# A change to a kernel

A Trainium2 kernel in Tile. Each change is traced through the code before it is run; then its result is given, and at the end why.

## The inputs

From the reference program:

~~~python
D_MODEL = 2048
BATCH = 1
SEQ = 512
DEPTH = 2
PLE_DIM = 256
EPS = 1e-6
MIX = D_MODEL
CHUNK = 128
A_HEAD = 128
A_WIDTH = MIX // 4
A_HEADS = A_WIDTH // A_HEAD
B_GROUP = 128
B_WIDTH = MIX // 4
B_GROUPS = B_WIDTH // B_GROUP
CONV_W = 3
C_WIDTH = MIX - A_WIDTH - B_WIDTH
C_V = 128
C_HEADS = C_WIDTH // C_V
C_NOPE = 128
C_ROPE = 64
KV_RANK = 512
ROPE_BASE = 10000.0
Q_BLOCK = 128
IN_SPLITS = (A_WIDTH, A_WIDTH, A_WIDTH,
             B_WIDTH, B_WIDTH, B_WIDTH, B_WIDTH,
             C_HEADS * (C_NOPE + C_ROPE), KV_RANK, C_ROPE, C_WIDTH)
IN_WIDTH = 3 * A_WIDTH + 4 * B_WIDTH + C_HEADS * (C_NOPE + C_ROPE) + KV_RANK + C_ROPE + C_WIDTH
kernel_name = 'hybrid_sgu_shortconv_mla_encoder'
_drawn_inputs = setup_inputs
def setup_inputs(seed: int = 0) -> dict:
    key = jax.random.key(seed)
    ks = jax.random.split(key, 24)
    f32 = jnp.float32
    def nrm(k, shape, scale):
        return jax.random.normal(k, shape, f32) * scale
    def gain(k, shape):
        return 1.0 + 0.01 * jax.random.normal(k, shape, f32)
    return {
        'x': jax.random.normal(ks[0], (BATCH, SEQ, D_MODEL), f32),
        'p': jax.random.normal(ks[1], (DEPTH, BATCH, SEQ, PLE_DIM), f32),
        'positions': jnp.broadcast_to(jnp.arange(SEQ, dtype=jnp.int32), (BATCH, SEQ)),
        'attn_norm': gain(ks[2], (DEPTH, D_MODEL)),
        'w_in': nrm(ks[3], (DEPTH, D_MODEL, IN_WIDTH), D_MODEL ** -0.5),
        'sgu_norm': gain(ks[4], (DEPTH, A_HEADS, A_HEAD)),
        'w_spatial': nrm(ks[5], (DEPTH, A_HEADS, CHUNK, CHUNK), CHUNK ** -0.5),
        'b_spatial': gain(ks[6], (DEPTH, A_HEADS, CHUNK)),
        'conv_w': nrm(ks[7], (DEPTH, CONV_W, B_WIDTH), CONV_W ** -0.5),
        'conv_b': nrm(ks[8], (DEPTH, B_WIDTH), 0.01),
        'kv_norm': gain(ks[9], (DEPTH, KV_RANK)),
        'w_ukv': nrm(ks[10], (DEPTH, KV_RANK, C_HEADS * (C_NOPE + C_V)), KV_RANK ** -0.5),
        'q_nope_norm': gain(ks[11], (DEPTH, C_NOPE)),
        'q_rope_norm': gain(ks[12], (DEPTH, C_ROPE)),
        'k_nope_norm': gain(ks[13], (DEPTH, C_NOPE)),
        'k_rope_norm': gain(ks[14], (DEPTH, C_ROPE)),
        'out_norm': gain(ks[15], (DEPTH, MIX)),
        'w_out': nrm(ks[16], (DEPTH, MIX, D_MODEL), MIX ** -0.5),
        'ple_norm': gain(ks[17], (DEPTH, D_MODEL)),
        'w_ple_gate': nrm(ks[18], (DEPTH, D_MODEL, D_MODEL), D_MODEL ** -0.5),
        'w_ple_proj': nrm(ks[19], (DEPTH, PLE_DIM, D_MODEL), PLE_DIM ** -0.5),
    }
def setup_inputs(seed=0):
    import zlib
    import numpy as np
    out = dict(_drawn_inputs(seed))
    spreads = {}
    factors = {'attn_norm': 3.048,
     'sgu_norm': 23.067,
     'b_spatial': 23.205,
     'conv_b': 8.0,
     'kv_norm': 5.831,
     'q_nope_norm': 8.0,
     'q_rope_norm': 8.0,
     'k_nope_norm': 8.0,
     'k_rope_norm': 8.0,
     'out_norm': 5.685,
     'ple_norm': 64.0}
    for name, (base, spread) in spreads.items():
        noise = np.random.default_rng([zlib.crc32(name.encode()), seed]).standard_normal(out[name].shape)
        drawn = base * np.exp(spread * noise) if base else spread * noise
        out[name] = __import__('jax').numpy.asarray(drawn.astype(out[name].dtype))
    for name, factor in factors.items():
        out[name] = (out[name] * factor).astype(out[name].dtype)
    return out
~~~

## The kernel

This version passes the check below. Parts that the changes do not touch are left out, as marked.

~~~python
import math
from contextlib import ExitStack
import numpy as np
import concourse.bass as bass
import concourse.tile as tile
from concourse import mybir
from concourse.masks import make_identity
from concourse._compat import with_exitstack
F32 = mybir.dt.float32
F32R = mybir.dt.float32r
I32 = mybir.dt.int32
AF = mybir.ActivationFunctionType
ALU = mybir.AluOpType
AX = mybir.AxisListType
P = 128
S = 512
NT = S // P
D = 2048
KD = D // P
DEPTH = 2
HEADS = 8
NPAIR = HEADS // 2
NOPE, ROPE, VD = 128, 64, 128
HALF = ROPE // 2
RANK = 512
KR = RANK // P
KP = 2
EPS = 1e-6
SCALE = (NOPE + ROPE) ** -0.5
OFF_U, OFF_V, OFF_ZA = 0, 512, 1024
OFF_B, OFF_C, OFF_H, OFF_ZB = 1536, 2048, 2560, 3072
OFF_Q = 3584
OFF_KV = OFF_Q + HEADS * (NOPE + ROPE)
OFF_KR = OFF_KV + RANK
OFF_ZC = OFF_KR + ROPE
G512 = [OFF_ZA, OFF_U, OFF_ZB, OFF_C, OFF_H, OFF_B, OFF_ZC, OFF_ZC + 512]
I_ZA, I_U, I_ZB, I_C, I_H, I_B, I_ZC0, I_ZC1 = range(8)
FQ = 2 * (NOPE + ROPE)
FK = FQ + HALF
C_ATTN, C_PLE, C_OUT, C_KVN, C_QN, C_KN, C_CW, C_CB, C_BS = 0, 16, 32, 48, 52, 53, 54, 66, 70
NCOL = 74
R_SGU, R_QR, R_KR = 0, 512, 576
NROW = 640
INV_FREQ = [
# ... lines 45 to 53 left out
TURNS = {2.0 ** 16: 0.37835047045272496, 2.0 ** 2: 0.6366197723675814}
NU = 60
ST, FN = (2, 2, 2, 1, 1), (1, 1, 0, 1, 0)
def _chunks(value, bits, n):
    out, rest = [], value
    for i in range(1, n + 1):
        step = 2.0 ** (-bits * i)
        c = math.floor(rest / step) * step
        out.append(c)
        rest -= c
    return out, rest
@with_exitstack
def trunk(ctx, tc, xT, pT, pos, freq, pars, rows, wsp, wckv, wv, w512, wq0, wq, wkv, wout, wgate, wple, outT):
    nc = tc.nc
    v, a, g, pe, sync = nc.vector, nc.scalar, nc.gpsimd, nc.tensor, nc.sync
    cst = ctx.enter_context(tc.tile_pool(name="cst", bufs=1))
    lay = ctx.enter_context(tc.tile_pool(name="lay", bufs=1))
    sml = ctx.enter_context(tc.tile_pool(name="sml", bufs=4))
    wst = ctx.enter_context(tc.tile_pool(name="wst", bufs=3))
    tmp = ctx.enter_context(tc.tile_pool(name="tmp", bufs=2))
    big = ctx.enter_context(tc.tile_pool(name="big", bufs=NU))
    psp = ctx.enter_context(tc.tile_pool(name="psp", bufs=8, space=bass.MemoryType.PSUM))
    drp = ctx.enter_context(tc.tile_pool(name="drp", bufs=1, space=bass.MemoryType.DRAM))
    cnt = [0]
    def nm(s):
        cnt[0] += 1
        return f"{s}{cnt[0]}"
    def U(s, dt=F32):
        return big.tile([P, S], dt, tag="u", name=nm(s))
    def T(s, tag, dt=F32):
        return tmp.tile([P, S], dt, tag=tag, name=nm(s), bufs=2)
    BANKS = {"mm": 2, "s": 3, "o": 1, "tr": 2}
    def bank(tag="tr"):
        return psp.tile([P, S], F32, tag=tag, name=nm(tag), bufs=BANKS[tag])
    def small(n, s="sm"):
        return sml.tile([P, n], F32, tag=f"{s}{n}", name=nm(s))
    W2, HS = 2 * S, S // 2
    ident = cst.tile([P, P], F32, name="ident")
    make_identity(nc, ident)
    ones = cst.tile([P, P], F32, name="ones")
    g.memset(ones, 1.0)
    mhalf = cst.tile([P, 32], F32, name="mhalf")
    g.memset(mhalf, -0.5)
    par = cst.tile([P, DEPTH * NCOL], F32, name="par")
    sync.dma_start(par, pars)
    warm = cst.tile([P, 1], F32, name="warm")
    a.activation(out=warm, in_=ones[:, 0:1], func=AF.Square)
    hdram = drp.tile([KD, P, S], F32, name="hdram")
    ydram = drp.tile([8, P, S], F32, name="ydram")
    mdram = drp.tile([KD, P, S], F32, name="mdram")
    def split(src, gain=None, hi=None, lo=None):
        if gain is None:
            a.copy(hi, src)
            v.tensor_tensor(out=lo, in0=src, in1=hi.bitcast(F32), op=ALU.subtract)
        else:
            a.activation(out=hi, in_=src, func=AF.Copy, scale=gain)
            v.scalar_tensor_tensor(out=lo, in0=src, scalar=gain, in1=hi.bitcast(F32),
                                   op0=ALU.mult, op1=ALU.subtract)
    def splitU(src, gain=None):
        hi, lo = U("hi", F32R), U("lo", F32R)
        split(src, gain, hi, lo)
        return hi, lo
    def wtile(s, tag, dt=F32):
        return wst.tile([P, W2], dt, tag=tag, name=nm(s), bufs={"R": 4, "raw": 4, "whi": 3, "wlo": 3}[tag])
    def parts(raw, n, tags=("whi", "wlo")):
        hi, lo = wtile("whi", tags[0], F32R), wtile("wlo", tags[1], F32R)
        split(raw[:, :n], None, hi[:, :n], lo[:, :n])
        return hi, lo
    def weight(load, n=2 * S, tags=("whi", "wlo")):
        raw = wtile("raw", "raw")
        load(raw)
        return parts(raw, n, tags)
    def kview(w, i, n, ft):
        return w.rearrange("p (f i c) -> p f i c", f=4, i=2)[:, :, i, :] if ft else w[:, i * n:(i + 1) * n]
    def like(ps, ft):
        return ps.rearrange("p (f c) -> p f c", f=4) if ft else ps
    def mm3(out, lh, ll, rh, rl, start, stop, **kw):
        pe.matmul(out, lh, rh, start=start, stop=False, **kw)
        pe.matmul(out, lh, rl, start=False, stop=False, **kw)
        pe.matmul(out, ll, rh, start=False, stop=stop, **kw)
    def ftload(w, u):
        return lambda raw: sync.dma_start(raw.rearrange("p (q c) -> p q c", q=2),
                                          w[2 * u:2 * u + 2].rearrange("q p c -> p q c"))
    class Stat:
        def __init__(self):
            self.acc = None
        def add(self, src):
            if self.acc is None:
                self.acc = tmp.tile([P, S], F32, tag="acc", name=nm("acc"), bufs=1)
                a.activation(out=self.acc, in_=src, func=AF.Square)
            else:
                sq = T("sq", "e2")
                a.activation(out=sq, in_=src, func=AF.Square)
                v.tensor_tensor(out=self.acc, in0=self.acc, in1=sq, op=ALU.add)
        def mean(self, n, eps=EPS):
            ps = bank()
            for t in range(NT):
                pe.matmul(ps[:, t:t + 1], self.acc[:, t * P:(t + 1) * P], ones[:, 0:1], start=True, stop=True)
            m = small(NT, "mean")
            v.tensor_scalar(out=m, in0=ps[:, 0:NT], scalar1=1.0 / n, scalar2=eps, op0=ALU.mult, op1=ALU.add)
            return m
    def rpow(m, n, out=None):
        r = small(n, "rs") if out is None else out
        g.tensor_tensor(out=r, in0=m, in1=mhalf[:, 0:n], op=ALU.pow)
        return r
    def rroot(m, n, count):
        g.tensor_scalar(out=m, in0=m, scalar1=1.0 / count, scalar2=EPS, op0=ALU.mult, op1=ALU.add)
        return rpow(m, n)
    def tokrow(r):
        d = T("diag", "e1")
        v.tensor_tensor(out=blocks(d), in0=ident.unsqueeze(1).to_broadcast([P, NT, P]),
                        in1=r.unsqueeze(2).to_broadcast([P, NT, P]), op=ALU.mult)
        ps = bank()
        pe.matmul(ps, ones, d, start=True, stop=True)
        rt = lay.tile([P, S], F32, tag="rT", name=nm("rT"), bufs=2)
        a.copy(rt, ps)
        return rt
    def blocks(t, n=4):
        return t.rearrange("p (b c) -> p b c", b=n)
    def scaled(x, r, n):
        x3 = blocks(x, n)
        v.tensor_tensor(out=x3, in0=x3, in1=r.unsqueeze(2).to_broadcast(list(x3.shape)), op=ALU.mult)
    def tables(res):
        W = NT * HALF
        pi = cst.tile([P, NT], I32, name="pi")
        g.dma_start(pi, pos)
        fr = cst.tile([P, HALF], F32, name="fr")
# ... lines 181 to 183 left out
        def w(s):
            return tmp.tile([P, W], F32, tag="rp", name=nm(s), bufs=4)
        def rnd(src, unit, s):
            m = 1.5 * 2.0 ** 23 * unit
            r = w(s)
            v.tensor_scalar(out=r, in0=src, scalar1=m, scalar2=None, op0=ALU.add)
            v.tensor_scalar(out=r, in0=r, scalar1=m, scalar2=None, op0=ALU.subtract)
            return r
# ... lines 192 to 228 left out
        sin = cst.tile([P, W], F32, name="sin")
# ... lines 230 to 233 left out
        cos = cst.tile([P, W], F32, name="cos")
        a.activation(out=cos, in_=ab, func=AF.Sin)
        res.extend((cos, sin))
    def rope_gains(row, cos, sin, scale, s):
        out = []
        for t, half in ((cos, 0), (sin, 1), (cos, 1), (sin, 0)):
            if isinstance(s, str):
                o = lay.tile([P, NT, HALF], F32, tag=f"{s}{len(out)}", name=nm(s))
# ... lines 242 to 249 left out
    def rope(x, tabs, nh, outs):
        c1, s2, c2, s1 = tabs
        def b(t):
            return t.unsqueeze(2).to_broadcast([P, NT, nh, HALF])
        x1, x2 = x[:, :, :, 0:HALF], x[:, :, :, HALF:ROPE]
        for lo, (xa, ta, xb, tb, op) in ((0, (x1, c1, x2, s2, ALU.subtract)), (HALF, (x2, c2, x1, s1, ALU.add))):
            m1 = tmp.tile([P, NT, nh, HALF], F32, tag="rp", name=nm("rp"), bufs=4)
            m2 = tmp.tile([P, NT, nh, HALF], F32, tag="rp", name=nm("rp"), bufs=4)
# ... lines 258 to 263 left out
    def transpose4(src):
        ps = bank()
        for t in range(NT):
            pe.transpose(ps[:, t * P:(t + 1) * P], src(t), ident)
        return ps
    col = lambda i, c: par[:, i * NCOL + c:i * NCOL + c + 1]
    class Operand:
        def __init__(self):
            self.x11, self.x21, self.x2, self.sa, self.sb = {}, {}, {}, {}, {}
        def put(self, k, src, gain):
            if k < KD // 2:
                for d, o in ((self.x11, 0), (self.x21, HS)):
                    t = U("xp", F32R)
                    split(src[:, o:o + HS], gain, t[:, 0:HS], t[:, HS:S])
                    d[k] = t
            else:
                self.x2[k - KD // 2] = splitU(src, gain)
        def plain(self, k, t):
            if k < KD // 2:
                x, o = (self.x11[k], t * P) if t < 2 else (self.x21[k], (t - 2) * P)
                return x[:, o:o + P], x[:, HS + o:HS + o + P]
            h, l = self.x2[k - KD // 2]
            return h[:, t * P:(t + 1) * P], l[:, t * P:(t + 1) * P]
        def combine(self, j, src, L):
# ... lines 288 to 298 left out
            self.sa[j], self.sb[j] = splitU(xa), splitU(xb)
        def get(self, name, k, t):
            o = t * P
            if name == "A11":
                x = self.x11[k]
                return x[:, o:o + P], x[:, HS + o:HS + o + P]
            d, off = {"A12": (self.x2, 0), "A22": (self.x2, HS), "S2": (self.sa, 0), "S3": (self.sa, HS),
                      "S4": (self.sb, 0), "S1": (self.sb, HS)}[name]
            h, l = d[k]
            return h[:, off + o:off + o + P], l[:, off + o:off + o + P]
    st = Stat()
    X = Operand()
    def load0(k):
        t = T("x", "e7")
        a.dma_start(t, xT[k])
        X.put(k, t, col(0, C_ATTN + k))
        st.add(t)
    trig = []
    for L in range(DEPTH):
        C = lambda c: col(L, c)
        row = lay.tile([P, NROW - R_QR], F32, tag="row", name=nm("row"))
        g.dma_start(row, rows[L, R_QR:].partition_broadcast(P))
        src = xT if L == 0 else hdram
        def ft(gi):
            def load(kk, raw):
                o = slice(kk % 2 * HS, (kk % 2 + 1) * HS)
                sync.dma_start(raw.rearrange("p (f c) -> p f c", f=4),
                               w512[L, gi, :, kk // 2, :, o].rearrange("f p c -> p f c"))
            return load, True
        def rowsof(*pieces):
            n = sum(p[2] for p in pieces)
            def load(kk, raw):
                d = raw[:, :2 * n].rearrange("p (i c) -> p i c", i=2)
                at = 0
                for w, o, c in pieces:
                    sync.dma_start(d[:, :, at:at + c], w[2 * kk:2 * kk + 2, :, o:o + c].rearrange("i p c -> p i c"))
                    at += c
            return load, False
        def spill(s):
            return drp.tile([NT, P, S], F32, name=nm(s))
        def fetch(dst, sp, c):
            g.dma_start(dst.rearrange("p (t c) -> p t c", t=NT), sp[:, :, c].rearrange("t p c -> p t c"))
        pb = {("c", t): bank(tg) for t, tg in zip(range(NT), ("mm", "mm", "tr", "tr"))}
        pb.update({("h", t): bank(tg) for t, tg in zip(range(NT), ("s", "s", "s", "o"))})
        blk = {"c": I_C, "h": I_H}
        def first(b):
            raw = wtile("raw", "raw")
            hi, lo = wtile("whi", "whi", F32R), wtile("wlo", "wlo", F32R)
            for i in range(2):
                sync.dma_start(kview(raw, i, S, True),
                               w512[L, blk[b], :, 0, :, i * P:(i + 1) * P].rearrange("f p c -> p f c"))
                split(*(kview(x, i, S, True) for x in (raw,)), None, kview(hi, i, S, True), kview(lo, i, S, True))
            return hi, lo
# ... lines 352 to 371 left out
        rN = lay.tile([P, NT], F32, tag="rN", name=nm("rN"))
        rpow(st.mean(D), NT, rN)
        rM = lay.tile([P, NT], F32, tag="rM", name=nm("rM"))
# ... lines 375 to 377 left out
        chd = spill("chd")
# ... lines 379 to 382 left out
        SLOTS = [("mm", "mm"), ("s", "s"), ("s", "o")]
        turn = [0]
        def pair(b0, b1, n, out, step):
# ... lines 386 to 389 left out
            def product(bk, name, w, kk, first=False):
                wh, wl = w
                for i in range(2):
                    for t in range(2):
                        ah, al = X.get(name, 2 * kk + i, t)
                        mm3(like(bk[t][:, :n], ftl), ah, al, kview(wh, i, n, ftl), kview(wl, i, n, ftl),
                            first and kk + i == 0, kk == KK - 1 and i == 1, skip_group_check=True)
                step()
            def pr(raw):
                return parts(raw, n2)
            def load(ld, kk, tag="raw"):
                raw = wtile("raw", tag)
                ld(kk, raw)
                return raw
            def add(x, y):
                v.tensor_tensor(out=x[:, :n2], in0=x[:, :n2], in1=y[:, :n2], op=ALU.add)
            def copied(bk, tag, r, o):
                cp = [T("ev", tag)[:, :n] for _ in range(2)]
                for t in range(2):
                    a.activation(out=cp[t], in_=bk[t][:, :n], func=AF.Copy, scale=r[:, o + t:o + t + 1])
                return cp
            def plus(cp, bk, r, o):
                for t in range(2):
                    v.scalar_tensor_tensor(out=cp[t], in0=bk[t][:, :n], scalar=r[:, o + t:o + t + 1], in1=cp[t],
                                           op0=ALU.mult, op1=ALU.add)
            bx = [bank(t) for t in tx]
            R = []
            bw = None
            for kk in range(KK):
                R.append(load(ld0, kk, "R"))
                raw = load(ld1, kk)
                product(bx, "A11", pr(R[kk]), kk, True)
                add(R[kk], raw)
                if kk == 1:
                    bw = [bank(t) for t in tw]
                if kk:
                    product(bw, "S1", pr(R[kk - 1]), kk - 1, True)
            c1 = copied(bx, "e1", rN, 0)
            product(bw, "S1", pr(R[KK - 1]), KK - 1, True)
            c5 = copied(bw, "e5", rM, 2)
            by = [bank(t) for t in ty]
            for kk in range(KK):
                raw = load(ld1, kk + KK)
# ... lines 433 to 448 left out
            for t in range(2):
                out(1, 2 + t, c5[t])
            by = [bank(t) for t in ty]
            for kk in range(KK):
                raw = load(ld0, kk + KK)
# ... lines 454 to 462 left out
            for t in range(2):
                out(0, 2 + t, c7[t])
        tasks = []
        def step(n=1):
            while tasks and n:
                try:
                    next(tasks[0])
                    n -= 1
                except StopIteration:
                    tasks.pop(0)
        def to(*sps):
            def out(j, t, x):
                sp, n = sps[j]
                g.dma_start(sp[t][:, :n], x[:, :n])
            return out
        def combos(ks):
            for k in ks:
                X.combine(k, src, L)
                yield
        bd, zbd, ud, zad, vd, ckd = (spill(s) for s in ("bd", "zbd", "ud", "zad", "vd", "ckd"))
        qd = [spill("qd") for _ in range(NPAIR)]
        zcd = [spill("zcd") for _ in range(2)]
        rows_ab = {}
        def task_b():
            st_b = Stat()
            cols = [slice(f * P, (f + 1) * P) for f in range(4)]
            def get(s, sp, f):
                x = U(s)
                fetch(x, sp, cols[f])
                return x
            x, z = get("ch", chd, 0), get("zb", zbd, 0)
            yield
            yield
            yield
            for f in range(4):
                w = lambda j: C(C_CW + 4 * j + f)
                ps = transpose4(lambda t: x[:, t * P:(t + 1) * P])
                y = U("yb")
                a.activation(out=y, in_=ps, func=AF.Identity, scale=w(1), bias=C(C_CB + f))
                b = get("b", bd, f)
                yield
                v.scalar_tensor_tensor(out=y[:, 1:S], in0=ps[:, 0:S - 1], scalar=w(0), in1=y[:, 1:S],
                                       op0=ALU.mult, op1=ALU.add)
                a.activation(out=z, in_=z, func=AF.Silu)
                yield
                v.scalar_tensor_tensor(out=y[:, 0:S - 1], in0=ps[:, 1:S], scalar=w(2), in1=y[:, 0:S - 1],
                                       op0=ALU.mult, op1=ALU.add)
                yield
                v.tensor_tensor(out=b, in0=b, in1=z, op=ALU.mult)
                if f < 3:
                    x = get("ch", chd, f + 1)
                yield
                ps = transpose4(lambda t: b[:, t * P:(t + 1) * P])
                v.tensor_tensor(out=y, in0=y, in1=ps, op=ALU.mult)
                g.dma_start(ydram[4 + f], y)
                if f < 3:
                    z = get("zb", zbd, f + 1)
                yield
                st_b.add(y)
                yield
            rows_ab[4] = tokrow(rpow(st_b.mean(512), NT))
        def task_a():
            ss = small(2 * NT, "ssa")
            for half in range(2):
                for hp in range(2):
                    c = slice(hp * HS, (hp + 1) * HS)
                    def get(s, sp):
                        x = U(s)
                        g.dma_start(x.rearrange("p (t c) -> p t c", t=2),
                                    sp[2 * half:2 * half + 2, :, c].rearrange("t p c -> p t c"))
                        return x
                    y, z, vl = get("u", ud), get("za", zad), get("vn", vd)
                    yield
                    yield
                    yield
                    a.activation(out=z, in_=z, func=AF.Silu)
                    yield
                    v.tensor_tensor(out=y, in0=y, in1=z, op=ALU.mult)
                    vh = U("vh", F32R)
                    a.copy(vh, vl)
                    yield
                    v.tensor_tensor(out=vl.bitcast(F32R), in0=vl, in1=vh.bitcast(F32), op=ALU.subtract)
                    wsh, wsl = weight(lambda raw: sync.dma_start(raw[:, 0:HS], wsp[L][:, c]), HS)
                    four = lambda x: x.rearrange("p (t h c) -> p t h c", t=2, h=2)
                    yield
                    ps = bank()
                    for h in range(2):
                        m = slice(h * P, (h + 1) * P)
                        mm3(ps[:, h * HS:(h + 1) * HS].rearrange("p (t c) -> p t c", t=2), wsh[:, m], wsl[:, m],
                            four(vh)[:, :, h, :], four(vl.bitcast(F32R))[:, :, h, :], True, True)
                    for h in range(2):
                        yh = four(y)[:, :, h, :]
                        v.scalar_tensor_tensor(out=yh, in0=ps[:, h * HS:(h + 1) * HS].rearrange("p (t c) -> p t c", t=2),
                                               scalar=C(C_BS + 2 * hp + h), in1=yh, op0=ALU.add, op1=ALU.mult)
                    yield
                    for t in range(2):
                        i = (2 * half + t) * 2 + hp
                        a.activation(out=ps[:, t * HS:(t + 1) * HS], in_=y[:, t * HS:(t + 1) * HS], func=AF.Square,
                                     accum_out=ss[:, i:i + 1])
                    yield
                    ps = bank()
                    for h in range(2):
                        for t in range(2):
                            o = (2 * h + t) * P
                            pe.transpose(ps[:, o:o + P], four(y)[:, t, h, :], ident)
                    x = U("ya")
                    a.copy(x, ps)
                    g.dma_start(ydram[2 * hp:2 * hp + 2, :, half * HS:(half + 1) * HS].rearrange("h p s -> p h s"),
                                x.rearrange("p (h s) -> p h s", h=2))
                    yield
            m = small(NT, "mean")
            s2 = ss.rearrange("p (t h) -> p t h", h=2)
            v.tensor_tensor(out=m, in0=s2[:, :, 0], in1=s2[:, :, 1], op=ALU.add)
            rows_ab[0] = tokrow(rroot(m, NT, 512))
        sgu = []
        ssk = lay.tile([P, NT], F32, tag="ssk", name=nm("ssk"))
        def out_v(j, t, x):
            if j == 1:
                sq = U("sq")
                a.activation(out=sq, in_=x, func=AF.Square, accum_out=ssk[:, t:t + 1])
                g.dma_start(ckd[t], x)
                return
            sq = T("sq", "e5")
            a.activation(out=sq, in_=x, func=AF.Square)
            m = small(4, "ms")
            v.tensor_reduce(out=m, in_=blocks(sq), axis=AX.X, op=ALU.add)
            r = rroot(m, 4, P)
            if not sgu:
                sgu.append(U("sgu"))
                g.dma_start(sgu[0], rows[L, R_SGU:R_SGU + 512].partition_broadcast(P))
            v.tensor_tensor(out=x, in0=x, in1=sgu[0], op=ALU.mult)
            scaled(x, r, 4)
            g.dma_start(vd[t], x)
        ck = []
        keys = []
        qtab, ktab = [], []
        def task_kr():
            xk, sq = U("xk")[:, 0:NT * ROPE], U("sq")
            for i in range(2):
                g.dma_start(blocks(xk)[:, :, i * HALF:(i + 1) * HALF], qd[i][:, :, FQ:FK].rearrange("t p c -> p t c"))
            qtab.extend(rope_gains(row[:, 0:ROPE], *trig, SCALE, "qt"))
            yield
            kt = U("kt")
            ktab.extend(rope_gains(row[:, R_KR - R_QR:], *trig, 1.0, kt))
            yield
            yield
            a.activation(out=sq[:, 0:NT * ROPE], in_=xk, func=AF.Square)
            m = small(4, "ms")
            v.tensor_reduce(out=m, in_=blocks(sq[:, 0:NT * ROPE]), axis=AX.X, op=ALU.add)
            r = rroot(m, NT, ROPE)
            yield
            scaled(xk, r, NT)
            d = sq.rearrange("p (t d c) -> p t d c", t=NT, d=2)
            rope(xk.rearrange("p (t h c) -> p t h c", t=NT, h=1), ktab, 1, [d])
            yield
            ps = transpose4(lambda t: d[:, t].rearrange("p d c -> p (d c)"))
            krh, krl = U("krh", F32R), U("krl", F32R)
            a.copy(krh, ps)
            v.tensor_tensor(out=krl[0:ROPE], in0=ps[0:ROPE], in1=krh[0:ROPE].bitcast(F32), op=ALU.subtract)
            g.memset(krl[ROPE:P].bitcast(F32), 0.0)
            keys.extend((krh, krl))
        def task_ck():
            skv = lay.tile([P, NT], F32, tag="skv", name=nm("skv"))
            g.tensor_scalar(out=ssk, in0=ssk, scalar1=1.0 / RANK, scalar2=EPS, op0=ALU.mult, op1=ALU.add)
            rpow(ssk, NT, skv)
            keys.append(skv)
            for f in range(KR):
                x = T("ck", "e7")
                fetch(x, ckd, slice(f * P, (f + 1) * P))
                for _ in range(8 if f == 0 else 2):
                    yield
                ps = transpose4(lambda t: x[:, t * P:(t + 1) * P])
                ck.append(splitU(ps, C(C_KVN + f)))
        ys = [None] * KD
        def task_y():
            order = (4, 5, 6, 7, 0, 1, 2, 3)
            got = {}
            def get(i):
                if i < len(order):
                    got[i] = U("y")
                    g.dma_start(got[i], ydram[order[i]])
            get(0)
            get(1)
            yield
            for i, k in enumerate(order):
                y = got.pop(i)
                get(i + 2)
                yield
                v.tensor_tensor(out=y, in0=y, in1=rows_ab[k // 4 * 4], op=ALU.mult)
                ys[k] = splitU(y, C(C_OUT + k))
                yield
        def drain():
            while tasks:
                step()
        tasks.append(combos((6, 7)))
        pair(ft(I_B), ft(I_ZB), 512, to((bd, 512), (zbd, 512)), step)
        drain()
        tasks.append(task_b())
        pair(ft(I_U), ft(I_ZA), 512, to((ud, 512), (zad, 512)), step)
        if L == 0:
            tasks.append(tables(trig))
        pair(rowsof((wv[L], 0, 512)), rowsof((wckv[L], 0, 512)), 512, out_v, step)
        drain()
        tasks.extend((task_a(), task_kr()))
        pair(rowsof((wq0[L], 0, FK)), rowsof((wq[L, 0], 0, FQ), (wq0[L], FK, HALF)), FK,
             to((qd[0], FK), (qd[1], FK)), step)
        pair(rowsof((wq[L, 1], 0, FQ)), rowsof((wq[L, 2], 0, FQ)), FQ, to((qd[2], FQ), (qd[3], FQ)), step)
        drain()
        def out_z(j, t, x):
            a.activation(out=x, in_=x, func=AF.Silu)
            g.dma_start(zcd[j][t], x)
        done = [0]
        def step6():
            done[0] += 1
            step(1 if done[0] <= 16 else 2)
        tasks.extend((task_ck(), task_y()))
        pair(ft(I_ZC0), ft(I_ZC1), 512, out_z, step6)
        drain()
        krh, krl, skv = keys
        qgain = small(1, "qg")
        v.tensor_scalar(out=qgain, in0=C(C_QN), scalar1=SCALE, scalar2=None, op0=ALU.mult)
        qr, qs = [None], {}
        raw, side, sz = {}, {}, {}
        def rms_parts(ps, scale, w):
            sq = T("sq", "e5")
            a.activation(out=sq[:, :w], in_=ps, func=AF.Square, scale=scale)
            m = small(1, "ms")
            v.tensor_reduce(out=m, in_=sq[:, :w], axis=AX.X, op=ALU.add)
            v.tensor_scalar(out=m, in0=m, scalar1=1.0 / w, scalar2=EPS, op0=ALU.mult, op1=ALU.add)
            r = rpow(m, 1)
            v.tensor_scalar(out=r, in0=r, scalar1=scale, scalar2=None, op0=ALU.mult)
            return r
        def kv(h):
            kn = U("kn")
            kvh, kvl = U("kvh", F32R), U("kvl", F32R)
            n = NOPE + VD
            wh, wl = weight(lambda r: sync.dma_start(r.rearrange("p (k c) -> p k c", k=2),
                                                     wkv[L, h].rearrange("k p c -> p k c")), tags=("R", "R"))
            for b in range(2):
                pb = bank("mm")
                for t in (2 * b, 2 * b + 1):
                    o = slice(t * P, (t + 1) * P)
                    ps = pb[:, t % 2 * n:(t % 2 + 1) * n]
                    for k in range(KR):
                        c = slice(k * n, (k + 1) * n)
                        mm3(ps, ck[k][0][:, o], ck[k][1][:, o], wh[:, c], wl[:, c], k == 0, k == KR - 1)
                for t in (2 * b, 2 * b + 1):
                    o = slice(t * P, (t + 1) * P)
                    ps = pb[:, t % 2 * n:(t % 2 + 1) * n]
                    r = rms_parts(ps[:, 0:NOPE], skv[:, t:t + 1], NOPE)
                    split(ps[:, NOPE:n], skv[:, t:t + 1], kvh[:, o], kvl[:, o])
                    a.activation(out=kn[:, o], in_=ps[:, 0:NOPE], func=AF.Copy, scale=r)
                yield
            raw[h] = kn, kvh, kvl
        def kside(h):
            kn, kvh, kvl = raw.pop(h)
            ps = transpose4(lambda t: kn[:, t * P:(t + 1) * P])
            side[h] = [splitU(ps, C(C_KN)), kvh, kvl]
        def qload(h):
            p, o = h // 2, h % 2
            q, sq = U("qn"), U("sq")
            fetch(q, qd[p], slice(o * P, (o + 1) * P))
            a.activation(out=sq, in_=q, func=AF.Square)
            m = small(4, "ms")
            v.tensor_reduce(out=m, in_=blocks(sq), axis=AX.X, op=ALU.add)
            scaled(q, rroot(m, NT, P), NT)
            if o == 0:
                x = U("qr")
                fetch(x, qd[p], slice(2 * P, 3 * P))
                a.activation(out=sq, in_=x, func=AF.Square)
                m = small(8, "ms")
                v.tensor_reduce(out=m, in_=blocks(sq, 8), axis=AX.X, op=ALU.add)
                scaled(x, rroot(m, 8, ROPE), 8)
                qr[0] = x
            d = sq.rearrange("p (t d c) -> p t d c", t=NT, d=2)
            x = qr[0].rearrange("p (t h c) -> p t h c", t=NT, h=2)[:, :, o:o + 1]
            rope(x, qtab, 1, [d])
            qs[h] = q, d
            z = U("zc")
            fetch(z, zcd[h // 4], slice(h % 4 * P, (h % 4 + 1) * P))
            sz[h] = z
        def qside(h):
            q, d = qs.pop(h)
            ps = transpose4(lambda t: q[:, t * P:(t + 1) * P])
            qt = splitU(ps, qgain)
            ps = transpose4(lambda t: d[:, t].rearrange("p d c -> p (d c)"))
            q2 = U("q2", F32R)
            a.copy(q2, ps)
            v.tensor_tensor(out=q2[ROPE:P], in0=ps[ROPE:P], in1=q2[ROPE:P].bitcast(F32), op=ALU.subtract)
            side[h] += [qt, q2]
            z = sz[h]
            ps = transpose4(lambda t: z[:, t * P:(t + 1) * P])
            sz[h] = U("sz")
            a.copy(sz[h], ps)
        st_c = Stat()
        def scores(h, half):
            (kh, kl), _, _, (qh, ql), q2 = side[h]
            pn = []
            for t in (2 * half, 2 * half + 1):
                o = slice(t * P, (t + 1) * P)
                ps = bank("s")
                pe.matmul(ps, qh[:, o], kh, start=True, stop=False)
                pe.matmul(ps, qh[:, o], kl, start=False, stop=False)
                pe.matmul(ps, ql[:, o], kh, start=False, stop=False)
                pe.matmul(ps, q2[:, o], krh, start=False, stop=False)
                pe.matmul(ps, q2[:, o], krl, start=False, stop=True)
                mx = small(1, "mx")
                v.tensor_reduce(out=mx, in_=ps, axis=AX.X, op=ALU.max, negate=True)
                e = U("e")
                sm = small(1, "sm")
                a.activation(out=e, in_=ps, func=AF.Exp, bias=mx, accum_out=sm)
                rc = small(1, "rc")
                v.reciprocal(rc, sm)
                a.activation(out=e, in_=e, func=AF.Copy, scale=rc)
                pn.append(e)
            return pn
        def weightsT(pn):
            out = []
            for jj in range(2):
                ps = bank()
                for j in range(2):
                    c = slice((2 * jj + j) * P, (2 * jj + j + 1) * P)
                    for i in range(2):
                        pe.transpose(ps[:, j * HS + i * P:j * HS + (i + 1) * P], pn[i][:, c], ident)
                out.append(splitU(ps))
            return out
        ybuf = [None]
        def values(h, half, pt2):
            _, vhh, vll, _, _ = side[h]
            if half == 0:
                ybuf[0] = U("yc")
            y = ybuf[0][:, half * HS:(half + 1) * HS]
            po = bank("o")[:, 0:HS]
            for k in range(NT):
                ph, pl = pt2[k // 2]
                c, o = slice(k * P, (k + 1) * P), slice(k % 2 * HS, (k % 2 + 1) * HS)
                mm3(po, vhh[:, c], vll[:, c], ph[:, o], pl[:, o], k == 0, k == NT - 1)
            v.tensor_tensor(out=y, in0=po, in1=sz[h][:, half * HS:(half + 1) * HS], op=ALU.mult)
            if half:
                ys[8 + h] = splitU(ybuf[0], C(C_OUT + 8 + h))
                st_c.add(ybuf[0])
        def wout_part(f, half, ps, q, w):
            wh, wl = w
            for i in range(4):
                c = slice((4 * q + i) * P, (4 * q + i + 1) * P)
                k = 8 * half + 4 * q + i
                mm3(ps, wh[:, c], wl[:, c], ys[k][0], ys[k][1], k % 8 == 0, k % 8 == 7)
        def fillers():
            for f in range(KD):
                ps = bank("mm")
                w = weight(ftload(wout[L, f], 0))
                for q in range(2):
                    wout_part(f, 0, ps, q, w)
                    if q == 1:
                        t = T("old", "e7")
                        g.dma_start(t, src[f])
                        v.tensor_tensor(out=t, in0=ps, in1=t, op=ALU.add)
                        sync.dma_start(mdram[f], t)
                    yield
        fl = fillers()
        def F(n=1):
            for _ in range(n):
                next(fl, None)
        gen = kv(0)
        next(gen)
        qload(0)
        F(ST[0])
        next(gen, None)
        F(ST[1])
        gen2 = kv(1)
        next(gen, None)
        kside(0)
        next(gen2)
# ... lines 836 to 839 left out
        next(gen2, None)
        gen = kv(2)
        pn = scores(0, 0)
        qload(1)
        F(ST[4])
        fl_n = FN
        for h in range(HEADS):
            more = h + 1 < HEADS
            p0 = weightsT(pn)
            pn = scores(h, 1)
            next(gen, None)
            F(fl_n[0])
            values(h, 0, p0)
# ... lines 853 to 855 left out
            if more:
                qside(h + 1)
            next(gen, None)
            F(fl_n[2])
            p1 = weightsT(pn)
            if more:
                pn = scores(h + 1, 0)
            next(gen, None)
            if h + 2 < HEADS:
                qload(h + 2)
            gen = kv(h + 3) if h + 3 < HEADS else iter(())
            F(fl_n[3])
            values(h, 1, p1)
            side.pop(h)
            sz.pop(h)
            F(fl_n[4])
        F(64)
        st_p = Stat()
        hs, xs = [], []
        pt = []
        for k in range(KP):
            t = T("p", "e1")
            sync.dma_start(t, pT[L, k])
            w = wtile("pt", "R", F32R)
            split(t, None, w[:, 0:S], w[:, S:W2])
            pt.append((w[:, 0:S], w[:, S:W2]))
        TAGS = ("mm", "s", "mm", "s", "s", "o")
        rC = [None]
        def ev_out(k, ps):
            t = T("mid", "e7")
            g.dma_start(t, mdram[k])
            if rC[0] is None:
                rC[0] = tokrow(rpow(st_c.mean(2 * 512), NT))
            hn = U("h")
            v.tensor_tensor(out=hn, in0=ps, in1=rC[0], op=ALU.mult)
            v.tensor_tensor(out=hn, in0=hn, in1=t, op=ALU.add)
            hs.append(hn)
            xs.append(splitU(hn, C(C_PLE + k)))
            st_p.add(hn)
        def groups(part, evac):
            for fs in [(0, 1, 2)] + [(f,) for f in range(3, KD)]:
                pss = {f: bank(TAGS[f % len(TAGS)]) for f in fs}
                ws = {}
                for u in range(2):
                    for f in fs:
                        part(f, u, pss[f], ws)
                        if u:
                            evac(f, pss[f])
        def out_part(f, u, ps, ws):
            if u == 0:
                ws[f] = weight(ftload(wout[L, f], 1))
            wout_part(f, 1, ps, u, ws[f])
        groups(out_part, ev_out)
        rT = tokrow(rpow(st_p.mean(D), NT))
        st = Stat()
        X = Operand()
        pw = {}
        def ev_gate(k, ps):
            last = L + 1 == DEPTH and k == KD - 1
            if k % 2 == 0:
                pw[0] = weight(lambda r: sync.dma_start(r[:, 0:S], wple[L, k // 2]), S)
            pp = bank()
            for i in range(KP):
                c = slice((k % 2 * KP + i) * P, (k % 2 * KP + i + 1) * P)
                mm3(pp, pw[0][0][:, c], pw[0][1][:, c], pt[i][0], pt[i][1], i == 0, i == KP - 1)
            t = T("gt", "e1")
            for o in ((slice(0, HS), slice(HS, S)) if last else (slice(0, S),)):
                v.tensor_tensor(out=t[:, o], in0=ps[:, o], in1=rT[:, o], op=ALU.mult)
                a.activation(out=t[:, o], in_=t[:, o], func=AF.Sigmoid)
                v.tensor_tensor(out=t[:, o], in0=t[:, o], in1=pp[:, o], op=ALU.mult)
                v.tensor_tensor(out=hs[k][:, o], in0=hs[k][:, o], in1=t[:, o], op=ALU.add)
# ... lines 927 to 934 left out
        def gate_part(f, u, ps, ws):
            wh, wl = weight(ftload(wgate[L, f], u))
            for i in range(8):
                c = slice(i * P, (i + 1) * P)
                k = 8 * u + i
                mm3(ps, wh[:, c], wl[:, c], xs[k][0], xs[k][1], k == 0, k == KD - 1)
        groups(gate_part, ev_gate)
def _ftiles(w):
    k, n = w.shape
    return np.ascontiguousarray(w.reshape(k // 512, 4, P, n // P, P).transpose(3, 0, 2, 1, 4)).reshape(n // P, k // 512, P, 512)
def _layout(x, p, positions, attn_norm, w_in, sgu_norm, w_spatial, b_spatial, conv_w, conv_b,
            kv_norm, w_ukv, q_nope_norm, q_rope_norm, k_nope_norm, k_rope_norm,
            out_norm, w_out, ple_norm, w_ple_gate, w_ple_proj):
    A = {}
# ... lines 949 to 961 left out
    A["w512"] = np.stack([np.stack([_ftiles(w_in[i][:, o:o + 512]) for o in G512]) for i in range(DEPTH)])
    hq = NOPE + ROPE
    def pair(i, q):
        o = OFF_Q + 2 * q * hq
        w = w_in[i]
        parts = [w[:, o:o + NOPE], w[:, o + hq:o + hq + NOPE], w[:, o + NOPE:o + hq], w[:, o + hq + NOPE:o + 2 * hq]]
        if q == 0:
            parts.append(w[:, OFF_KR:OFF_KR + ROPE])
        return np.concatenate(parts, 1).reshape(KD, P, -1)
    A["wq0"] = np.stack([pair(i, 0) for i in range(DEPTH)])
    A["wq"] = np.stack([np.stack([pair(i, q) for q in range(1, NPAIR)]) for i in range(DEPTH)])
    A["wkv"] = np.ascontiguousarray(w_ukv.reshape(DEPTH, 2, 2, P, HEADS, NOPE + VD).transpose(0, 4, 1, 3, 2, 5)) \
        .reshape(DEPTH, HEADS, 2, P, 512)
    A["wout"] = np.stack([_ftiles(w) for w in w_out])
# ... lines 976 to 979 left out
def kernel(**inputs):
# ... lines 981 to 985 left out
    for name, t in arrays.items():
        t = np.ascontiguousarray(t)
        feed[f"in_{name}_dram"] = t
        args.append(nc.dram_tensor(f"in_{name}_dram", t.shape, mybir.dt.from_np(t.dtype), kind="ExternalInput").ap())
    args.append(nc.dram_tensor("out_0_dram", (KD, P, S), F32, kind="ExternalOutput").ap())
# ... lines 991 to 995 left out
~~~

## The check

Each version is built for the chip and then run in the instruction-level simulator with its race detector on. The run must end, and the outputs must be finite and agree with the reference within bounds. A version can fail by a data race, a semaphore race, a deadlock, NaN or inf, wrong values, a read of memory that it has not written, or a refusal by the build. The simulator fills memory that was never written with NaN and refuses most reads of bytes that still belong to an earlier tile. Tile gives a tile its slot at its first write; tiles of one tag take their slots in the order in which the code first writes them, while other ready work may be reordered; a deadlock over slots is found when the kernel is built.

## Change 1, to the kernel above

~~~diff
--- before.py
+++ after.py
@@ -483,42 +483,57 @@
         qd = [spill("qd") for _ in range(NPAIR)]
         zcd = [spill("zcd") for _ in range(2)]
         rows_ab = {}
-        def task_b():
-            st_b = Stat()
-            cols = [slice(f * P, (f + 1) * P) for f in range(4)]
-            def get(s, sp, f):
-                x = U(s)
-                fetch(x, sp, cols[f])
-                return x
-            x, z = get("ch", chd, 0), get("zb", zbd, 0)
+        ycd = drp.tile([4, P, S], F32, name=nm("ycd"))
+        cols = [slice(f * P, (f + 1) * P) for f in range(4)]
+        def get(s, sp, f):
+            x = U(s)
+            fetch(x, sp, cols[f])
+            return x
+        def task_conv():
+            x = get("ch", chd, 0)
             yield
             yield
             yield
             for f in range(4):
                 w = lambda j: C(C_CW + 4 * j + f)
                 ps = transpose4(lambda t: x[:, t * P:(t + 1) * P])
-                y = U("yb")
+                y = U("yc")
                 a.activation(out=y, in_=ps, func=AF.Identity, scale=w(1), bias=C(C_CB + f))
-                b = get("b", bd, f)
                 yield
                 v.scalar_tensor_tensor(out=y[:, 1:S], in0=ps[:, 0:S - 1], scalar=w(0), in1=y[:, 1:S],
                                        op0=ALU.mult, op1=ALU.add)
-                a.activation(out=z, in_=z, func=AF.Silu)
+                if f < 3:
+                    x = get("ch", chd, f + 1)
                 yield
                 v.scalar_tensor_tensor(out=y[:, 0:S - 1], in0=ps[:, 1:S], scalar=w(2), in1=y[:, 0:S - 1],
                                        op0=ALU.mult, op1=ALU.add)
+                g.dma_start(ycd[f], y)
+                yield
+                yield
+        def task_b():
+            st_b = Stat()
+            b, z = get("b", bd, 0), get("zb", zbd, 0)
+            yield
+            yield
+            yield
+            for f in range(4):
+                a.activation(out=z, in_=z, func=AF.Silu)
+                y = U("yb")
+                g.dma_start(y, ycd[f])
                 yield
                 v.tensor_tensor(out=b, in0=b, in1=z, op=ALU.mult)
                 if f < 3:
-                    x = get("ch", chd, f + 1)
+                    z = get("zb", zbd, f + 1)
+                yield
                 yield
                 ps = transpose4(lambda t: b[:, t * P:(t + 1) * P])
                 v.tensor_tensor(out=y, in0=y, in1=ps, op=ALU.mult)
                 g.dma_start(ydram[4 + f], y)
                 if f < 3:
-                    z = get("zb", zbd, f + 1)
+                    b = get("b", bd, f + 1)
                 yield
                 st_b.add(y)
+                yield
                 yield
             rows_ab[4] = tokrow(rpow(st_b.mean(512), NT))
         def task_a():
@@ -575,17 +590,19 @@
             v.tensor_tensor(out=m, in0=s2[:, :, 0], in1=s2[:, :, 1], op=ALU.add)
             rows_ab[0] = tokrow(rroot(m, NT, 512))
         sgu = []
-        ssk = lay.tile([P, NT], F32, tag="ssk", name=nm("ssk"))
         def out_v(j, t, x):
             if j == 1:
-                sq = U("sq")
-                a.activation(out=sq, in_=x, func=AF.Square, accum_out=ssk[:, t:t + 1])
+                m = small(1, "ssk")
+                a.activation(out=U("sq"), in_=x, func=AF.Square, accum_out=m)
+                r = rroot(m, 1, RANK)
+                a.activation(out=x, in_=x, func=AF.Copy, scale=r)
                 g.dma_start(ckd[t], x)
                 return
             sq = T("sq", "e5")
-            a.activation(out=sq, in_=x, func=AF.Square)
             m = small(4, "ms")
-            v.tensor_reduce(out=m, in_=blocks(sq), axis=AX.X, op=ALU.add)
+            for h in range(4):
+                c = slice(h * P, (h + 1) * P)
+                a.activation(out=sq[:, c], in_=x[:, c], func=AF.Square, accum_out=m[:, h:h + 1])
             r = rroot(m, 4, P)
             if not sgu:
                 sgu.append(U("sgu"))
@@ -622,10 +639,6 @@
             g.memset(krl[ROPE:P].bitcast(F32), 0.0)
             keys.extend((krh, krl))
         def task_ck():
-            skv = lay.tile([P, NT], F32, tag="skv", name=nm("skv"))
-            g.tensor_scalar(out=ssk, in0=ssk, scalar1=1.0 / RANK, scalar2=EPS, op0=ALU.mult, op1=ALU.add)
-            rpow(ssk, NT, skv)
-            keys.append(skv)
             for f in range(KR):
                 x = T("ck", "e7")
                 fetch(x, ckd, slice(f * P, (f + 1) * P))
@@ -654,7 +667,7 @@
         def drain():
             while tasks:
                 step()
-        tasks.append(combos((6, 7)))
+        tasks.extend((combos((6, 7)), task_conv()))
         pair(ft(I_B), ft(I_ZB), 512, to((bd, 512), (zbd, 512)), step)
         drain()
         tasks.append(task_b())
@@ -678,40 +691,35 @@
         tasks.extend((task_ck(), task_y()))
         pair(ft(I_ZC0), ft(I_ZC1), 512, out_z, step6)
         drain()
-        krh, krl, skv = keys
+        krh, krl = keys
         qgain = small(1, "qg")
         v.tensor_scalar(out=qgain, in0=C(C_QN), scalar1=SCALE, scalar2=None, op0=ALU.mult)
         qr, qs = [None], {}
-        raw, side, sz = {}, {}, {}
-        def rms_parts(ps, scale, w):
-            sq = T("sq", "e5")
-            a.activation(out=sq[:, :w], in_=ps, func=AF.Square, scale=scale)
-            m = small(1, "ms")
-            v.tensor_reduce(out=m, in_=sq[:, :w], axis=AX.X, op=ALU.add)
-            v.tensor_scalar(out=m, in0=m, scalar1=1.0 / w, scalar2=EPS, op0=ALU.mult, op1=ALU.add)
-            r = rpow(m, 1)
-            v.tensor_scalar(out=r, in0=r, scalar1=scale, scalar2=None, op0=ALU.mult)
-            return r
-        def kv(h):
+        raw, side, sz, rcs = {}, {}, {}, {}
+        def kv(h, tag="mm"):
             kn = U("kn")
             kvh, kvl = U("kvh", F32R), U("kvl", F32R)
             n = NOPE + VD
             wh, wl = weight(lambda r: sync.dma_start(r.rearrange("p (k c) -> p k c", k=2),
                                                      wkv[L, h].rearrange("k p c -> p k c")), tags=("R", "R"))
             for b in range(2):
-                pb = bank("mm")
+                pb = bank(tag)
                 for t in (2 * b, 2 * b + 1):
                     o = slice(t * P, (t + 1) * P)
                     ps = pb[:, t % 2 * n:(t % 2 + 1) * n]
                     for k in range(KR):
                         c = slice(k * n, (k + 1) * n)
                         mm3(ps, ck[k][0][:, o], ck[k][1][:, o], wh[:, c], wl[:, c], k == 0, k == KR - 1)
-                for t in (2 * b, 2 * b + 1):
-                    o = slice(t * P, (t + 1) * P)
-                    ps = pb[:, t % 2 * n:(t % 2 + 1) * n]
-                    r = rms_parts(ps[:, 0:NOPE], skv[:, t:t + 1], NOPE)
-                    split(ps[:, NOPE:n], skv[:, t:t + 1], kvh[:, o], kvl[:, o])
-                    a.activation(out=kn[:, o], in_=ps[:, 0:NOPE], func=AF.Copy, scale=r)
+                o = slice(b * HS, (b + 1) * HS)
+                two = lambda x: x.rearrange("p (t c) -> p t c", t=2)
+                pn, pv = two(pb)[:, :, 0:NOPE], two(pb)[:, :, NOPE:n]
+                sq = T("sq", "e5")[:, 0:HS]
+                a.activation(out=two(sq), in_=pn, func=AF.Square)
+                m = small(2, "ms")
+                v.tensor_reduce(out=m, in_=two(sq), axis=AX.X, op=ALU.add)
+                r = rroot(m, 2, NOPE)
+                split(pv, None, two(kvh[:, o]), two(kvl[:, o]))
+                v.tensor_tensor(out=two(kn[:, o]), in0=pn, in1=r.unsqueeze(2).to_broadcast([P, 2, NOPE]), op=ALU.mult)
                 yield
             raw[h] = kn, kvh, kvl
         def kside(h):
@@ -750,14 +758,20 @@
             a.copy(q2, ps)
             v.tensor_tensor(out=q2[ROPE:P], in0=ps[ROPE:P], in1=q2[ROPE:P].bitcast(F32), op=ALU.subtract)
             side[h] += [qt, q2]
-            z = sz[h]
-            ps = transpose4(lambda t: z[:, t * P:(t + 1) * P])
-            sz[h] = U("sz")
-            a.copy(sz[h], ps)
+        def zside(h, half):
+            z = sz[h][:, half * HS:(half + 1) * HS]
+            scaled(z, rcs[h][:, 2 * half:2 * half + 2], 2)
+            ps = bank()[:, 0:HS]
+            for i in range(2):
+                pe.transpose(ps[:, i * P:(i + 1) * P], z[:, i * P:(i + 1) * P], ident)
+            a.copy(z, ps)
+            return z
         st_c = Stat()
         def scores(h, half):
             (kh, kl), _, _, (qh, ql), q2 = side[h]
             pn = []
+            if half == 0:
+                rcs[h] = small(NT, "rc")
             for t in (2 * half, 2 * half + 1):
                 o = slice(t * P, (t + 1) * P)
                 ps = bank("s")
@@ -771,9 +785,7 @@
                 e = U("e")
                 sm = small(1, "sm")
                 a.activation(out=e, in_=ps, func=AF.Exp, bias=mx, accum_out=sm)
-                rc = small(1, "rc")
-                v.reciprocal(rc, sm)
-                a.activation(out=e, in_=e, func=AF.Copy, scale=rc)
+                v.reciprocal(rcs[h][:, t:t + 1], sm)
                 pn.append(e)
             return pn
         def weightsT(pn):
@@ -792,12 +804,13 @@
             if half == 0:
                 ybuf[0] = U("yc")
             y = ybuf[0][:, half * HS:(half + 1) * HS]
+            z = zside(h, half)
             po = bank("o")[:, 0:HS]
             for k in range(NT):
                 ph, pl = pt2[k // 2]
                 c, o = slice(k * P, (k + 1) * P), slice(k % 2 * HS, (k % 2 + 1) * HS)
                 mm3(po, vhh[:, c], vll[:, c], ph[:, o], pl[:, o], k == 0, k == NT - 1)
-            v.tensor_tensor(out=y, in0=po, in1=sz[h][:, half * HS:(half + 1) * HS], op=ALU.mult)
+            v.tensor_tensor(out=y, in0=po, in1=z, op=ALU.mult)
             if half:
                 ys[8 + h] = splitU(ybuf[0], C(C_OUT + 8 + h))
                 st_c.add(ybuf[0])
@@ -823,7 +836,7 @@
         def F(n=1):
             for _ in range(n):
                 next(fl, None)
-        gen = kv(0)
+        gen = kv(0, "s")
         next(gen)
         qload(0)
         F(ST[0])
~~~

### Trace

1. Hunks in order.
 - Layer scope gains a DRAM tile `ycd` [4,128,512], `cols` and `get`.
 - `task_b` splits into `task_conv` (`ch` in, conv, spill to `ycd`) and `task_b` (`bd`, `zbd`, `ycd` in, `ydram` out).
 - `out_v`: lay tile `ssk` goes. `ckd` rows are normalised before the spill (new tag `ssk1`), and four `accum_out` squares replace one reduce.
 - `task_ck`: `skv` goes. `task_conv` is queued behind `combos((6, 7))`. `keys` unpacks to two.
 - `kv`: `rms_parts` goes, statistics cover two tiles at once (`ms2`, `rs2`), bank tag is a parameter.
 - `qside` drops the z transpose. `zside` scales and transposes one half of z in place through a `tr` bank.
 - `scores` stores 1/sum in `rcs[h]` (`rc4`) and leaves e unnormalised. `values` calls `zside`. `kv(0, "s")`.

2. Does `chd` hold its data when `task_conv` runs during the B/ZB pair? The lines after `chd = spill("chd")` are left out. That pair's outputs go only to `bd` and `zbd`, and the earlier `task_b`, queued straight after it, already read `chd`. So its writers precede the pair, and Tile orders DRAM-tile accesses. `bd`, `zbd` are read only by `task_b`, queued after the pair and its drain.

3. Is `ycd` complete before it is read? Conv trip f=0: the activation writes all of y, two vector ops fix columns 1..511 and 0..510, then `g.dma_start(ycd[f], y)`. Trips 1 and 2 repeat; trip 3 skips the next `x`. `drain()` exhausts conv before `task_b()` is appended, so all four planes are written in code order before `g.dma_start(y, ycd[f])`. The Trainium skill says two DMAs on one queue are not ordered, so a completion wait is needed; Tile generates that from the tracked DRAM tile.

4. Do the `big` slots suffice? After all combines, `get` names x11 (8 tiles), x2 (16), sa (16), sb (16): 56 of 60. x21 is never fetched by a product. Four remain. Conv starts after the two combine steps. At its peak it holds the next x and y, with the old x already transposed: 2 to 3. New `task_b` holds b, z, y; the next z comes after `b*z`, the next b after the transpose: within 4. The old version held x, z, y, b. In the V/CK pair, `sgu` and one `sq` are as before.

5. Do the task lengths fit? Conv yields 3+4·4=19, behind combos' 2; `task_b` yields 3+4·6=27, as before. `drain()` covers any excess, so the step counts of `task_conv` and `task_b` carry no correctness.

6. PSUM for conv: `ps` of tag `tr` spans two yields. `SLOTS` uses mm, s and o only, and the initial `tr` banks belong to the finished c phase. No wait cycle.

7. Is the new `out_v` right? `accum_out=m` writes the whole [P,1]; `rroot(m, 1, RANK)` gives (sum/512+eps)^-0.5, the former `skv`. Every token row is scaled by it before the up-projection, which is linear, so k and v come out as before. In place on x: could the pair reuse x afterwards? Part of `pair` is left out, but `out_z` rewrites x in place for both j under the same routine. For j=0, h=0..3 squares fill `m[:, 0]`..`m[:, 3]`, slices 0:128 to 384:512, before gpsimd reads m: the same sums.

8. `kv`, b=0: `two(pb)` is [128,2,256]; pn takes columns 0:128, pv 128:256 of each tile. `two(sq)` is [128,2,128] and m is [128,2]. `rroot(m, 2, NOPE)` runs on gpsimd with SBUF operands only. kn is one PSUM input times one broadcast SBUF input, legal on vector; split likewise has one PSUM input. b=1 writes 256:512, so kn, kvh, kvl are full. The matmul groups in the bank are sequential, so a second `start` only clears bits of a finished sum. The Trainium skill says a ScalarE and a VectorE access to one bank and quadrant collide; Tile serialises same-bank pairs between engines, so the square, copy and reads of pb are ordered.

9. Does deferring 1/sum give the same values? po is [channel, query]. z from `fetch` has query token on the partition and tile t on the free axis. `rcs[h][:, t:t+1]` has query token on the partition for tile t. half=0 scales tiles 0,1 with columns 0:2; half=1 scales tiles 2,3 with columns 2:4. After transposition z is [channel, query] and `po * z` carries 1/sum per query. e is at most 1 after the max subtraction, and its sum is at least about 1, so nothing overflows.

10. Are all `rcs` columns written before they are read? h=0: `scores(0,0)` writes 0,1; `scores(0,1)` writes 2,3; `values(0,0)` reads 0:2; `scores(1,0)` takes a new tile; `values(0,1)` reads the old 2:4. Two live tiles against four slots. At h=7 no new tile is taken. No column is unwritten.

11. In-place z: the vector scaling precedes two transposes, then `a.copy(z, ps)` overwrites the half. These are write-read-write overlaps on a tracked tile, so they are ordered. The halves are disjoint, and `sz.pop(h)` comes after both. z is filled by `qload(h)` before `values(h, 0)`. The `zside` bank is a `tr` slot, and earlier `tr` tiles end at split reads that wait for nothing later. `U("sz")` is gone, so `big` pressure drops.

12. `kv(0, "s")`: both halves take one of three s slots, read out at once. The ZC pair's banks are finished, and fillers use mm only. Nothing that frees s waits on a later bank.

13. Stale names: printed uses of `ssk`, `skv`, `rms_parts` are gone. `keys` is extended only by `task_kr`, with two. `get` inside `task_a` and `task_y` is their own local.

14. SBUF space per partition: big 122880, wst 14·4096=57344, tmp e1, e2, e5, e7 16384, acc 2048, rp 2048, cst about 2976, lay about 6784, sml 12 tags·128=1536. That is 212000 against about 212992. The change adds `ssk1`, `ms2`, `rs2`, `rc4` (512) and drops `ms1`, `rc1`, and the two lay tiles (320): +192, giving 212192. Left-out lines may hold further small tiles, so about 800 bytes of printed margin remain, not a proof.

15. Forecast: no ordering, coverage or value fault follows from the printed lines. The riskiest new access is the in-place half z with deferred 1/sum, closed by `scaled(z, rcs[h][:, 2 * half:2 * half + 2], 2)` matching the columns written in `scores`. The residual doubt is the tight SBUF total. A pass is expected.

Verdict before the run: it passes the check (chance of passing: 84 in 100).

### Result

The version passed the check. It also gave the right result on a Trainium2 chip.

## Why change 1 passed

A near version deadlocked:

~~~text
DeadlockException: Deadlock detected!
Tile sq511_2650 (needed by I-2651, InstActivation from kernel.py::596) is waiting for a slot of tag 'e5' of pool 'tmp' (bufs=2); all of that tag's slots are held by ev460_2371, ev461_2372.
Tile raw685_3552 (needed by I-3553, InstDMACopy from kernel.py::334) is waiting for a slot of tag 'R' of pool 'wst' (bufs=4); all of that tag's slots are held by raw559_2879, raw567_2908, raw575_2948, raw582_2990.
Tile ev592_3044 (needed by I-3046, InstActivation from kernel.py::409) is waiting for a slot of tag 'e1' of pool 'tmp' (bufs=2); all of that tag's slots are held by ev455_2346, ev456_2347.
[cut]
~~~

From that version to this one:

~~~diff
--- before.py
+++ after.py
@@ -594,5 +594,5 @@
             if j == 1:
                 m = small(1, "ssk")
-                a.activation(out=T("sq", "e5"), in_=x, func=AF.Square, accum_out=m)
+                a.activation(out=U("sq"), in_=x, func=AF.Square, accum_out=m)
                 r = rroot(m, 1, RANK)
                 a.activation(out=x, in_=x, func=AF.Copy, scale=r)
@@ -920,5 +920,4 @@
             wout_part(f, 1, ps, u, ws[f])
         groups(out_part, ev_out)
-        return
         rT = tokrow(rpow(st_p.mean(D), NT))
         st = Stat()
~~~

The tightest place is `out_v` at `j == 1`. In `pair`, `c5 = copied(bw, "e5", rM, 2)` fills both slots of tag `e5`, and `out(1, 2 + t, c5[t])` then hands one of those tiles to `out_v` as `x`. The square needs a scratch output while `x` must stay live: the later `AF.Copy` and `g.dma_start(ckd[t], x)` still use it. The passing version writes the scratch to `U("sq")`, tag `u` of the 60-slot `big` pool, so no `e5` slot is needed.

The near version wrote it to `T("sq", "e5")`. Its message says that `sq511_2650` waits for tag `e5` with both slots held by `ev460_2371` and `ev461_2372`. Those are likely the two `c5` tiles, whose name `ev` and tag match `copied`. The first cannot be released until the square that waits for its slot has run. The `R` and `e1` waits are likely queued behind this one. The rule, two slots held by tiles whose release needs a third, comes from the code and the message. The removed `return` does not bear on this cycle.

The new DRAM hop `ycd` is closed by `drain()` ahead of `tasks.append(task_b())` and by Tile's tracking. The deferred 1/sum is closed by matching `rcs` columns in `scores` and `zside`.

The trace in hindsight. The forecast was right. Steps 3, 9 and 10 closed the new value paths. Step 4 counted `big` and mentioned "one `sq`", but no step asked why that scratch avoids `e5`, which both `c5` tiles fill; that is the real slot risk.

The recounts agree: 56 tiles, 19 and 27 yields, 212000 + 192 = 212192 bytes on the printed lines.

Steps 2, 6, 7 and 14 leaned partly on left-out lines. The pass settles the space doubt of step 14 for the build; the chip run gave the right result too.

To carry over. When an evacuation callback in a Tile kernel gains or moves a scratch tile, count the slots of its tag against the tiles its caller still holds, including the argument itself. Here two `e5` tiles held by `pair` leave none for `out_v`.
